# A change to a kernel

A Trainium2 kernel in Tile for eight cores. Each change is traced through the code before it is run; then its result is given, and at the end why.

## The inputs

From the reference program:

~~~python
D_MODEL = 1024
BATCH = 1
SEQ = 2048
DEPTH = 1
SB_HEAD_DIM = 64
SB_WIDTH = D_MODEL // 2
SB_HEADS = SB_WIDTH // SB_HEAD_DIM
GLA_HEADS = 4
GLA_WIDTH = D_MODEL - SB_WIDTH
GLA_DV = GLA_WIDTH // GLA_HEADS
GLA_DK = GLA_DV // 2
GLA_KEY_WIDTH = GLA_HEADS * GLA_DK
GLA_GATE_RANK = 16
GLA_GATE_NORMALIZER = 16.0
GLA_CHUNK = 64
Q_BLOCK = 128
D_FF = 2816
CONV_WIDTH = 3
EPS = 1e-6
IN_SPLITS = (SB_WIDTH, SB_WIDTH, SB_WIDTH,
             GLA_KEY_WIDTH, GLA_KEY_WIDTH, GLA_WIDTH,
             GLA_GATE_RANK, GLA_WIDTH)
IN_COLS = sum(IN_SPLITS)
kernel_name = "hybrid_stickbreak_gla_convffn"
_drawn_inputs = setup_float32
def setup_float32(seed: int = 0) -> dict:
    key = jax.random.key(0)
    ks = jax.random.split(key, 16)
    nrm = lambda k, shape, s: jax.random.normal(k, shape, dtype=jnp.float32) * s
    gain = lambda k, shape: 1.0 + 0.02 * jax.random.normal(k, shape, dtype=jnp.float32)
    return {
        "x": nrm(ks[0], (BATCH, SEQ, D_MODEL), 1.0),
        "attn_norm_g": gain(ks[1], (DEPTH, D_MODEL)),
        "w_in": nrm(ks[2], (DEPTH, D_MODEL, IN_COLS), D_MODEL ** -0.5),
        "w_gate_up": nrm(ks[3], (DEPTH, GLA_GATE_RANK, GLA_KEY_WIDTH), GLA_GATE_RANK ** -0.5),
        "b_gate_up": nrm(ks[4], (DEPTH, GLA_KEY_WIDTH), 0.1),
        "sb_out_g": gain(ks[5], (DEPTH, SB_WIDTH)),
        "gla_out_g": gain(ks[6], (DEPTH, GLA_WIDTH)),
        "w_out": nrm(ks[7], (DEPTH, D_MODEL, D_MODEL), D_MODEL ** -0.5),
        "ffn_norm_g": gain(ks[8], (DEPTH, D_MODEL)),
        "w_ffn_up": nrm(ks[9], (DEPTH, D_MODEL, 2 * D_FF), D_MODEL ** -0.5),
        "conv_w": nrm(ks[10], (DEPTH, CONV_WIDTH, 2 * D_FF), CONV_WIDTH ** -0.5),
        "conv_b": nrm(ks[11], (DEPTH, 2 * D_FF), 0.01),
        "w_ffn_down": nrm(ks[12], (DEPTH, D_FF, D_MODEL), D_FF ** -0.5),
        "final_norm_g": gain(ks[13], (D_MODEL,)),
    }
def setup_float32(seed=0):
    import zlib
    import numpy as np
    out = dict(_drawn_inputs(seed))
    spreads = {}
    factors = {'b_gate_up': 3.629,
     'sb_out_g': 4.625,
     'gla_out_g': 7.774,
     'ffn_norm_g': 4.874,
     'conv_b': 8.0,
     'final_norm_g': 2.743}
    for name, (base, spread) in spreads.items():
        noise = np.random.default_rng([zlib.crc32(name.encode()), seed]).standard_normal(out[name].shape)
        drawn = base * np.exp(spread * noise) if base else spread * noise
        out[name] = __import__('jax').numpy.asarray(drawn.astype(out[name].dtype))
    for name, factor in factors.items():
        out[name] = (out[name] * factor).astype(out[name].dtype)
    return out
def setup_inputs():
    return {k: jnp.asarray(v).astype(jnp.bfloat16) for k, v in setup_float32(0).items()}
~~~

## The kernel

This version passes the check below. Lines that stand in the diff are not repeated here, as marked.

~~~python
import numpy as np
import ml_dtypes
import concourse.bass as bass
from concourse import mybir
F32 = mybir.dt.float32
BF16 = mybir.dt.bfloat16
F16 = mybir.dt.float16
ALU = mybir.AluOpType
ACT = mybir.ActivationFunctionType
S = 2048
D = 1024
FF = 2816
NI = FF // 128
NA = 9
# ... lines 15 to 21 stand in the diff
    ident = np.eye(128, dtype=np.float32)
    u = np.arange(128)[:, None]
    s = np.arange(128)[None, :]
    strict = (u < s).astype(np.float32)
    gla = ((u <= s) & (u // 64 == s // 64)).astype(np.float32)
    lo = np.zeros((128, 128), np.float32)
    lo[:64, :] = 1.0
    ones = np.ones((128, 128), np.float32)
    gla4 = np.tile(gla, (1, 4))
    scan = np.tile((np.arange(512) % 64 != 0).astype(np.float32)[None, :], (128, 1))
# ... lines 32 to 41 stand in the diff
        nc.inline_tensor(ch, name="cst_h"),
        nc.inline_tensor(sel, name="cst_sel"),
    )
def kernel(tc, ins, outs):
    nc = tc.nc
    x = ins["x"]
    out = outs[0]
    pid = nc.partition_id()
    hh = pid // 2
    cb_d, ch_d, sel_d = _consts(nc)
    pers = tc.alloc_tile_pool(name="pers", bufs=1)
# ... lines 53 to 64 stand in the diff
    ones_b = cb[:, 384:512]
# ... lines 66 to 76 stand in the diff
    w_in = ins["w_in"]
# ... lines 78 to 140 stand in the diff
    lrT = p1.tile([16, 8, 128], BF16, name="lrT")
    nc.vector.tensor_copy(lrT[:], plr[:])
    pgw = psum([128, 8, 64], F32, "mm", 2)
# ... lines 144 to 170 stand in the diff
    def up_load(dst, i0, n, k, eng):
        return eng.dma_start(
            out=dst[:, k, :, :],
            in_=w_up[0, k * 128:(k + 1) * 128, :].rearrange("p (h c) -> p h c", h=2)[:, :, i0 * 128:(i0 + n) * 128],
        )
    gate_inst = None
    late = []
    stgA = p2.tile([88, 128], BF16, name="stgA")
    stgB = p2.tile([96, 128], BF16, name="stgB")
    nc.sync.dma_start(out=stgA[:], in_=ins["conv_w"][0, 0:2, :].rearrange("t (r p) -> (t r) p", p=128))
    nc.sync.dma_start(out=stgB[0:44, :], in_=ins["conv_w"][0, 2, :].rearrange("(r p) -> r p", p=128))
# ... lines 182 to 220 stand in the diff
        p = proj(256)
        xm = W.tile([128, 512], F32, name="xm", tag="xm", bufs=1)
        xr = W.tile([64, 512], F32, name="xr", tag="xr", bufs=1)
        nc.vector.tensor_scalar(xm[:], p[:], bgf[:], -40.0, ALU.add, ALU.max)
        nc.vector.tensor_scalar(xr[:], p[0:64, :], bgf[0:64, :], -40.0, ALU.add, ALU.min)
        ogs = W.tile([128, 512], BF16, name="ogs", tag="ogs", bufs=1)
        nc.vector.tensor_scalar(ogs[64:128, :], p[64:128, :], goutf[64:128, :], None, ALU.mult)
        nc.scalar.activation(xm[:], xm[:], ACT.Exp, scale=-1.0)
        nc.scalar.activation(xm[:], xm[:], ACT.Ln, bias=1.0)
        sig = W.tile([128, 512], BF16, name="sig", tag="sig", bufs=1)
        nc.scalar.activation(sig[64:128, :], xm[64:128, :], ACT.Exp, scale=-1.0)
        sog = W.tile([128, 512], BF16, name="sog", tag="sog", bufs=2)
        nc.vector.tensor_tensor(sog[64:128, :], ogs[64:128, :], sig[64:128, :], ALU.mult)
        nc.vector.scalar_tensor_tensor(xr[:], xr[:], 40.0, xm[0:64, :], ALU.add, ALU.subtract)
        bb = W.tile([64, 512], F32, name="bb", tag="bb", bufs=1)
        nc.vector.tensor_tensor_scan(bb[:], m_scan[0:64, :], xr[:], 0.0, ALU.mult, ALU.add)
        eb = W.tile([128, 512], F32, name="eb", tag="eb", bufs=1)
        nc.scalar.activation(eb[0:64, :], bb[:], ACT.Exp, scale=1.0 / 16)
        nc.scalar.activation(eb[64:128, :], bb[:], ACT.Exp, scale=-1.0 / 16)
        nc.vector.tensor_copy(dec[:, 8 * c:8 * c + 8], eb[0:64, 63:512:64])
        p = proj(128)
        nc.vector.scalar_tensor_tensor(qd[0:64, cs], p[0:64, :], 0.125, eb[0:64, :], ALU.mult, ALU.mult)
        nc.vector.tensor_tensor(kiT[0:64, cs], p[64:128, :], eb[64:128, :], ALU.mult)
# ... lines 244 to 266 stand in the diff
        pa = psum([128, 4, 128], F32, "g", 1)
        for t in range(4):
            b0 = c * 512 + t * 128
            nc.tensor.matmul(pa[:, t, :], kiT[:, b0:b0 + 128], qd[:, b0:b0 + 128], start=True, stop=True)
        am = W.tile([128, 4, 128], BF16, name="am", tag="am", bufs=1)
        nc.vector.tensor_tensor(am[:].rearrange("p a b -> p (a b)"), pa[:].rearrange("p a b -> p (a b)"), m_gla4, ALU.mult)
        po = psum([128, 512], F32, "g", 1)
        for t in range(4):
            nc.tensor.matmul(
                po[:, t * 128:(t + 1) * 128], vn[:, 4 * c + t, 64:192], am[:, t, :],
                start=(t == 0), stop=False, skip_group_check=True,
            )
            for a in range(2):
                n = 8 * c + 2 * t + a
                if n == 0:
                    continue
                q0 = t * 128 + a * 64
                nc.tensor.matmul(
                    po[:, q0:q0 + 64],
                    Pv[:, n, :, :].rearrange("p a b -> p (a b)"),
                    qd[:, c * 512 + q0:c * 512 + q0 + 64],
# ... lines 288 to 308 stand in the diff
                nc.vector.scalar_tensor_tensor(e[:, q0:q0 + 128], e[:, q0:q0 + 128], ECLAMP, m_strict, ALU.min, ALU.mult)
                if q0 + 128 < 512:
                    nc.vector.tensor_scalar(e[:, q0 + 128:], e[:, q0 + 128:], ECLAMP, None, ALU.min)
            else:
                nc.vector.tensor_scalar(e[:], e[:], ECLAMP, None, ALU.min)
            sp = W.tile([128, 512], F16, name="sp", tag="sp", bufs=3)
            nc.scalar.activation(sp[:, q0:], e[:, q0:], ACT.Ln, bias=1.0)
            L = psum([128, 512], F32, "L", 2)
            last = R is None
            nc.tensor.matmul(L[:, q0:], tri_h, sp[:, q0:], start=True, stop=last, skip_group_check=True)
            r0 = q0 + 128 if i >= 0 else 0
            if not last:
                nc.tensor.matmul(L[:, r0:], ones_h, R[:, r0:], start=False, stop=True, skip_group_check=True)
            if j > 0:
                Rn = W.tile([128, 512], F16, name="R", tag="R", bufs=3)
                if i >= 0:
                    nc.vector.tensor_copy(Rn[:, q0:q0 + 128], sp[:, q0:q0 + 128])
# ... lines 326 to 332 stand in the diff
            w = W.tile([128, 512], BF16, name="ww", tag="ww", bufs=3)
            nc.vector.tensor_tensor(w[:, q0:], e[:, q0:], g[:, q0:], ALU.mult)
            nc.tensor.matmul(
                pO[:, q0:], vn[:, j, 0:128], w[:, q0:], start=(j == 4 * c + 3), stop=(j == 0), skip_group_check=True
            )
        osq = W.tile([64, 512], BF16, name="osq", tag="osq", bufs=1)
        nc.scalar.activation(osq[:], pO[0:64, :], ACT.Square)
# ... lines 340 to 355 stand in the diff
            for k in range(8):
                late.append(up_load(wuA, 0, NA, k, nc.sync))
    for ld in late:
        tc.add_manual_dep(
# ... lines 360 to 394 stand in the diff
            out=wd[:, q * 11:(q + 1) * 11, :],
# ... lines 396 to 481 stand in the diff
    pers.release()
~~~

## The check

Each version is built for the chip and then run in the instruction-level simulator with its race detector on. The run must end, and the outputs must be finite and agree with the reference within bounds. A version can fail by a data race, a semaphore race, a deadlock, NaN or inf, wrong values, a read of memory that it has not written, or a refusal by the build. The simulator fills memory that was never written with NaN and refuses most reads of bytes that still belong to an earlier tile. Tile gives a tile its slot at its first write; tiles of one tag take their slots in the order in which the code first writes them, while other ready work may be reordered; a deadlock over slots is found when the kernel is built. The race detector takes semaphore waits and drains, with what follows from them, as order. Queue order serves between TensorE's matmuls and transposes, except in the row-tile case below; on another engine it does not order a compute instruction's write after an earlier compute instruction's read, whatever the distance. It also counts as data races, when nothing orders them, two engines on one PSUM bank and 32-partition quadrant, reads included; two matmuls from different row tiles of one tiling mode into one bank and quadrant; and two Pool instructions in which different Q7 cores both read or both write the same 16 partitions, the cores being counted from each operand's start partition. A wait on an engine's compute instruction covers its earlier compute instructions. Most reads of SBUF or PSUM bytes last written under another tensor's name are refused, padding included.

## Change 1, to the kernel above

~~~diff
--- before.py
+++ after.py
@@ -15,7 +15,8 @@
 EPS = 1e-6
 GROUPS = [list(range(8))]
 ECLAMP = 1e19
-TW = 258
+TW = 264
+NE = 6
 def input_shard_spec():
     return {}
 def _consts(nc):
@@ -32,10 +33,13 @@
     cb = np.concatenate([ident, strict, lo, ones, gla4, scan], 1).astype(ml_dtypes.bfloat16)
     tri = (u >= s).astype(np.float32)
     ch = np.concatenate([tri, ones], 1).astype(np.float16)
-    sel = np.zeros((8, 16, 2), np.float32)
-    for r in range(1, 8):
-        sel[r, 2 * r, 0] = 1.0
-        sel[r, 2 * r + 1, 1] = 1.0
+    sel = np.zeros((8, 22, 8), np.float32)
+    for r in range(8):
+        for j in range(2):
+            if r > 0:
+                sel[r, 2 * r + j, j] = 1.0
+            for c in range(1, 4):
+                sel[r, 14 + 2 * c + j, 2 * c + j] = 1.0
     sel = sel.astype(ml_dtypes.bfloat16)
     return (
         nc.inline_tensor(cb, name="cst_bf"),
@@ -53,12 +57,21 @@
     p2 = tc.alloc_tile_pool(name="p2", bufs=1)
     p1 = tc.alloc_tile_pool(name="p1", bufs=1, side="right")
     ps = tc.alloc_tile_pool(name="ps", bufs=1, space=bass.MemoryType.PSUM)
+    nc.scalar.preload_act_table_set("natural_log_exp_and_others")
+    cb = pers.tile([128, 1536], BF16, name="cb")
     xn = pers.tile([128, 2, D], BF16, name="xn")
-    for t in range(2):
-        eng = nc.sync if t == 0 else nc.scalar
-        eng.dma_start(out=xn[:, t, :], in_=x[0, bass.ds(pid * 256 + t * 128, 128), :])
-    cb = pers.tile([128, 1536], BF16, name="cb")
-    nc.sync.dma_start(out=cb[:], in_=cb_d[:, :])
+    def xload(c, eng):
+        eng.dma_start(
+            out=xn[(c % 2) * 64:(c % 2) * 64 + 64, c // 2, :],
+            in_=x[0, bass.ds(pid * 64 + c * 512, 64), :],
+        )
+    stg0 = p1.tile([8, 128], BF16, name="stg0")
+    xload(0, nc.sync)
+    xload(1, nc.scalar)
+    nc.sync.dma_start(out=cb[:, 0:128], in_=cb_d[:, 0:128])
+    nc.scalar.dma_start(out=stg0[:], in_=ins["attn_norm_g"][0, :].rearrange("(r p) -> r p", p=128))
+    xload(2, nc.sync)
+    xload(3, nc.scalar)
     ident = cb[:, 0:128]
     m_strict = cb[:, 128:256]
     ones_lo = cb[:, 256:384]
@@ -66,11 +79,8 @@
     m_gla4 = cb[:, 512:1024]
     m_scan = cb[:, 1024:1536]
     ch = pers.tile([128, 256], F16, name="ch")
-    nc.scalar.dma_start(out=ch[:], in_=ch_d[:, :])
     tri_h = ch[:, 0:128]
     ones_h = ch[:, 128:256]
-    stg0 = p1.tile([8, 128], BF16, name="stg0")
-    nc.sync.dma_start(out=stg0[:], in_=ins["attn_norm_g"][0, :].rearrange("(r p) -> r p", p=128))
     w1 = p1.tile([128, 8, 512], BF16, name="w1")
     wlr = p1.tile([128, 8, 16], BF16, name="wlr")
     wg = p1.tile([16, 64], BF16, name="wg")
@@ -78,63 +88,74 @@
     def wcol(dst, off, n, eng):
         eng.dma_start(out=dst, in_=w_in[0, :, bass.ds(off, n)].rearrange("(k p) c -> p k c", p=128))
     wcol(w1[:, :, 0:64], pid * 64, 64, nc.sync)
-    wcol(w1[:, :, 64:128], pid * 64 + 512, 64, nc.scalar)
+    wcol(w1[:, :, 64:128], pid * 64 + 512, 64, nc.sync)
+    wcol(w1[:, :, 384:448], pid * 64 + 1024, 64, nc.sync)
+    wcol(w1[:, :, 448:512], pid * 64 + 2048, 64, nc.sync)
     nc.sync.dma_start(out=wlr[:], in_=w_in[0, :, 2560:2576].rearrange("(k p) c -> p k c", p=128))
-    nc.scalar.dma_start(out=wg[:], in_=ins["w_gate_up"][0, :, bass.ds(hh * 64, 64)])
-    wcol(w1[:, :, 384:448], pid * 64 + 1024, 64, nc.sync)
-    wcol(w1[:, :, 128:192], hh * 64 + 1536, 64, nc.scalar)
+    nc.sync.dma_start(out=wg[:], in_=ins["w_gate_up"][0, :, bass.ds(hh * 64, 64)])
+    wcol(w1[:, :, 320:384], pid * 64 + 2576, 64, nc.sync)
+    wcol(w1[:, :, 128:192], hh * 64 + 1536, 64, nc.sync)
     wcol(w1[:, :, 192:256], hh * 64 + 1792, 64, nc.sync)
-    wcol(w1[:, :, 320:384], pid * 64 + 2576, 64, nc.scalar)
-    wcol(w1[:, :, 448:512], pid * 64 + 2048, 64, nc.sync)
+    nc.sync.dma_start(out=ch[:], in_=ch_d[:, :])
+    nc.sync.dma_start(out=cb[:, 128:1536], in_=cb_d[:, 128:1536])
     bgb = pers.tile([128, 1], BF16, name="bgb")
-    nc.vector.memset(bgb[:], 0.0)
+    gout = pers.tile([128, 1], BF16, name="gout")
     nc.sync.dma_start(out=bgb[0:64, :], in_=ins["b_gate_up"][0, bass.ds(hh * 64, 64)].rearrange("(p o) -> p o", o=1))
-    gout = pers.tile([128, 1], BF16, name="gout")
-    nc.scalar.dma_start(out=gout[0:64, :], in_=ins["sb_out_g"][0, bass.ds(pid * 64, 64)].rearrange("(p o) -> p o", o=1))
-    nc.scalar.dma_start(out=gout[64:128, :], in_=ins["gla_out_g"][0, bass.ds(pid * 64, 64)].rearrange("(p o) -> p o", o=1))
-    bgf = pers.tile([128, 1], F32, name="bgf")
-    nc.vector.tensor_copy(bgf[:], bgb[:])
-    goutf = pers.tile([128, 1], F32, name="goutf")
-    nc.vector.tensor_copy(goutf[:], gout[:])
-    nc.scalar.preload_act_table_set("natural_log_exp_and_others")
+    nc.sync.dma_start(out=gout[0:64, :], in_=ins["sb_out_g"][0, bass.ds(pid * 64, 64)].rearrange("(p o) -> p o", o=1))
+    nc.sync.dma_start(out=gout[64:128, :], in_=ins["gla_out_g"][0, bass.ds(pid * 64, 64)].rearrange("(p o) -> p o", o=1))
+    epst = pers.tile([128, 1], F32, name="epst")
+    nc.vector.memset(epst[:], EPS)
     def psum(shape, dt, tag, bufs):
         return ps.tile(shape, dt, name=tag, tag=tag, bufs=bufs)
+    hT = p1.tile([128, 4, 8, 64, 8], BF16, name="hT")
+    hown = p1.tile([128, 4, 64, 8], BF16, name="hown")
     g1 = p1.tile([128, 8], F32, name="g1")
-    pt = psum([128, 8], BF16, "mm", 2)
-    nc.tensor.transpose(pt[:], stg0[:], ident[0:8, 0:8])
-    nc.vector.tensor_copy(g1[:], pt[:])
-    hT = p1.tile([128, 8, 8, 256], BF16, name="hT")
-    hown = p1.tile([128, 8, 256], BF16, name="hown")
     for t in range(2):
         sq = p1.tile([128, D], BF16, name="sqx", tag="sqx", bufs=1)
         ssq = p1.tile([128, 1], F32, name="ssqx", tag="ssqx", bufs=2)
-        if t == 0:
+        if t == 1:
             nc.vector.scalar_tensor_tensor(sq[:], xn[:, t, :], 1.0, xn[:, t, :], ALU.mult, ALU.mult, accum_out=ssq[:])
         else:
             nc.scalar.activation(sq[:], xn[:, t, :], ACT.Square, accum_out=ssq[:])
         rs = p1.tile([128, 1], F32, name="rsx", tag="rsx", bufs=2)
-        epsb = p1.tile([128, 1], F32, name="epsb", tag="epsb", bufs=2)
-        nc.vector.tensor_scalar(epsb[:], ssq[:], 1.0 / D, EPS, ALU.mult, ALU.add)
-        nc.scalar.activation(rs[:], epsb[:], ACT.Ln)
+        nc.scalar.activation(rs[:], ssq[:], ACT.Ln, scale=1.0 / D, bias=epst[:])
         nc.scalar.activation(rs[:], rs[:], ACT.Exp, scale=-0.5)
+        if t == 0:
+            pt = psum([128, 8], BF16, "mm", 2)
+            nc.tensor.transpose(pt[:], stg0[:], ident[0:8, 0:8])
+            nc.vector.tensor_copy(g1[:], pt[:])
         xs = p1.tile([128, D], BF16, name="xs", tag="xs", bufs=2)
         nc.vector.tensor_scalar(xs[:], xn[:, t, :], rs[:], None, ALU.mult)
         pT = psum([128, 8, 128], BF16, "z", 2)
         for k in range(8):
             nc.tensor.transpose(pT[:, k, :], xs[:, k * 128:(k + 1) * 128], ident)
-        nc.vector.tensor_tensor(
-            hown[:, :, t * 128:(t + 1) * 128], pT[:], g1[:].unsqueeze(2).to_broadcast([128, 8, 128]), ALU.mult
-        )
-    def bcast(dst, src, **kw):
-        with tc.collective(replica_groups=GROUPS, shared_outs=[dst], sems=1) as cc:
-            (recv,) = cc.sems
-            inc = cc.remote_dma_broadcast_einops(dst, src, remote_sem=recv, **kw)
-            cc.wait_inc(recv, inc, acquire=[dst])
+        for c2 in range(2):
+            nc.vector.tensor_tensor(
+                hown[:, 2 * t + c2, :, :].rearrange("p t k -> p k t"),
+                pT[:, :, c2 * 64:c2 * 64 + 64],
+                g1[:].unsqueeze(2).to_broadcast([128, 8, 64]),
+                ALU.mult,
+            )
+    def bcast(pairs, **kw):
+        with tc.collective(replica_groups=GROUPS, shared_outs=[d for d, _ in pairs], sems=len(pairs)) as cc:
+            incs = [
+                cc.remote_dma_broadcast_einops(d, sr, remote_sem=sm, **kw)
+                for (d, sr), sm in zip(pairs, cc.sems)
+            ]
+            for (d, _), sm, inc in zip(pairs, cc.sems, incs):
+                cc.wait_inc(sm, inc, acquire=[d])
     bcast(
-        hT[:].rearrange("p r k t -> p r (k t)"),
-        hown[:].rearrange("p k t -> p (k t)"),
+        [
+            (hT[:, c].rearrange("p r t k -> p r (t k)"), hown[:, c].rearrange("p t k -> p (t k)"))
+            for c in range(4)
+        ],
         repeat="R p f -> S p R f",
     )
+    bgf = pers.tile([128, 1], F32, name="bgf")
+    nc.vector.tensor_copy(bgf[0:64, :], bgb[0:64, :])
+    nc.vector.memset(bgf[64:128, :], 0.0)
+    goutf = pers.tile([128, 1], F32, name="goutf")
+    nc.vector.tensor_copy(goutf[:], gout[:])
     plr = psum([16, 8, 128], BF16, "mm", 2)
     for k in range(8):
         nc.tensor.transpose(plr[:, k, :], wlr[:, k, :], ident)
@@ -144,27 +165,23 @@
     for k in range(8):
         nc.tensor.matmul(pgw[:, k, :], lrT[:, k, :], wg[:], start=True, stop=True)
     nc.vector.tensor_copy(w1[:, :, 256:320], pgw[:])
-    qT = p2.tile([128, S], BF16, name="qT")
+    qd = p2.tile([64, S], BF16, name="qd")
+    kiT = p2.tile([64, S], BF16, name="kiT")
+    kn = p2.tile([128, 16, 64], BF16, name="kn")
+    Pv = p2.tile([64, 32, 2, 64], BF16, name="Pv")
+    dec = p2.tile([64, 32], F32, name="dec")
+    qk = p2.tile([128, S], BF16, name="qk")
     kT = p2.tile([128, S], BF16, name="kT")
-    qd = p2.tile([128, S], BF16, name="qd")
-    kiT = p2.tile([128, S], BF16, name="kiT")
     vn = p2.tile([128, 16, 192], BF16, name="vn")
-    kn2 = p2.tile([128, 16, 2, 64], BF16, name="kn2")
-    Tall = p2.tile([64, 32, 64], F32, name="Tall")
-    Pv = p2.tile([128, 32, 2, 64], BF16, name="Pv")
-    dec = p2.tile([64, 32], F32, name="dec")
-    snd_g = p2.tile([128, 8, TW], BF16, name="snd_g")
-    snd_s = p2.tile([64, 8, TW], BF16, name="snd_s")
-    for tl in (qT, kT, qd, kiT):
-        nc.gpsimd.memset(tl[64:128, :], 0.0)
-    nc.gpsimd.memset(kn2[64:128, :, 0, :], 0.0)
-    nc.gpsimd.memset(kn2[0:64, :, 1, :], 0.0)
-    nc.gpsimd.memset(Pv[64:128, :, :, :], 0.0)
-    nc.gpsimd.memset(Pv[0:64, 0, :, :], 0.0)
-    nc.vector.memset(snd_g[:, 0, 0:2], 0.0)
-    nc.vector.memset(snd_s[:, 0, 0:2], 0.0)
+    snd_s = p2.tile([64, 4, 8, 66], BF16, name="snd_s")
+    nc.gpsimd.memset(kT[64:128, :], 0.0)
+    nc.gpsimd.memset(Pv[:, 0, :, :], 0.0)
     rcv_g = pers.tile([128, 8, TW], BF16, name="rcv_g")
     oT = pers.tile([128, 8, TW], BF16, name="oT")
+    snd_g = pers.tile([128, 8, 4, 66], BF16, name="snd_g")
+    x1 = pers.tile([128, 8, TW], BF16, name="x1")
+    nc.vector.memset(snd_g[:, 0, 0, 0:2], 0.0)
+    nc.vector.memset(snd_s[:, 0, 0, 0:2], 0.0)
     wo = pers.tile([128, 8, D], BF16, name="wo")
     wuA = pers.tile([128, 8, 2, NA * 128], BF16, name="wuA")
     w_up = ins["w_ffn_up"]
@@ -182,39 +199,99 @@
     nc.sync.dma_start(out=stgB[44:88, :], in_=ins["conv_b"][0, :].rearrange("(r p) -> r p", p=128))
     nc.sync.dma_start(out=stgB[88:96, :], in_=ins["ffn_norm_g"][0, :].rearrange("(r p) -> r p", p=128))
     cw = pers.tile([128, 184], F32, name="cw")
-    xh = pers.tile([16, D], BF16, name="xh")
+    xh = pers.tile([22, D], BF16, name="xh")
     nc.vector.memset(xh[0:2, :], 0.0)
-    nc.sync.dma_start(
-        out=xh[2:16, :],
-        in_=x[0, 254:2046, :].rearrange("(r q) d -> r q d", q=256)[:, 0:2, :],
-    )
-    sel = pers.tile([16, 2], BF16, name="sel")
-    nc.sync.dma_start(out=sel[:], in_=sel_d[bass.ds(pid, 1), :, :].rearrange("o a b -> (o a) b"))
+    for r in range(1, 8):
+        nc.scalar.dma_start(out=xh[2 * r:2 * r + 2, :], in_=x[0, r * 64 - 2:r * 64, :])
+    for c in range(1, 4):
+        nc.scalar.dma_start(out=xh[14 + 2 * c:16 + 2 * c, :], in_=x[0, bass.ds(pid * 64 + (c * 512 - 2), 2), :])
+    sel = pers.tile([22, 8], BF16, name="sel")
+    nc.scalar.dma_start(out=sel[:], in_=sel_d[bass.ds(pid, 1), :, :].rearrange("o a b -> (o a) b"))
     W = p2
     prevT = None
+    def exchange(chunks, with_gla):
+        pairs = [(oT[0:64, :, c * 66:(c + 1) * 66], snd_s[:, c]) for c in chunks]
+        if with_gla:
+            pairs.append((rcv_g[:], snd_g[:].rearrange("p s c t -> p s (c t)")))
+        bcast(pairs, rearrange="R p S f -> S p R f")
+    x1g = snd_g[:].rearrange("p s c t -> p s (c t)")
+    x1q = rcv_g
+    rfb = pers.tile([128, TW], BF16, name="rfb")
+    def gla_norm():
+        for h in range(4):
+            pg = psum([128, 512], F32, "g", 1)
+            for a in range(2):
+                nc.tensor.matmul(pg[:, 0:TW], ones_lo, rcv_g[:, 2 * h + a, :], start=(a == 0), stop=(a == 1))
+            rg = pers.tile([128, TW], F32, name="rg", tag="rg", bufs=1)
+            nc.scalar.activation(rg[64:128, :], pg[64:128, 0:TW], ACT.Ln, scale=1.0 / 128, bias=epst[64:128, :])
+            nc.scalar.activation(rg[64:128, :], rg[64:128, :], ACT.Exp, scale=-0.5)
+            for a in range(2):
+                nc.vector.tensor_tensor(oT[64:128, 2 * h + a, :], rcv_g[64:128, 2 * h + a, :], rg[64:128, :], ALU.mult)
+    def w_out(c0, n, mg, act, tags):
+        nt = n * 66
+        cols = slice(c0 * 66, c0 * 66 + nt)
+        for gi, m0 in enumerate(range(0, 8, mg)):
+            p = psum([128, 512], F32, tags[gi % len(tags)], 2)
+            for mi in range(mg):
+                ms = slice((m0 + mi) * 128, (m0 + mi + 1) * 128)
+                b0 = mi * nt
+                pv = p[:, b0:b0 + nt].rearrange("p (c t) -> p c t", t=66)
+                nc.tensor.matmul(
+                    pv[:, :, 0:2], xh[:, ms], sel[:, 2 * c0:2 * (c0 + n)].rearrange("p (c j) -> p c j", j=2),
+                    start=(mi == 0), stop=False, skip_group_check=True,
+                )
+                c = c0
+                while c < c0 + n:
+                    w = 2 if (c % 2 == 0 and c + 1 < c0 + n) else 1
+                    o0 = (c % 2) * 64
+                    nc.tensor.matmul(
+                        pv[:, c - c0:c - c0 + w, 2:66], xn[:, c // 2, ms], ident[:, o0:o0 + w * 64],
+                        start=False, stop=False, skip_group_check=True,
+                    )
+                    c += w
+                for r in range(8):
+                    nc.tensor.matmul(
+                        p[:, b0:b0 + nt], wo[:, r, ms], oT[:, r, cols], start=False, stop=(r == 7), skip_group_check=True
+                    )
+            pp = p[:, 0:mg * nt].rearrange("p (m t) -> p m t", m=mg)
+            nc.vector.tensor_copy(x1[:, m0:m0 + mg, cols], pp)
+            if act:
+                nc.scalar.activation(x1q[:, m0:m0 + mg, cols], pp, ACT.Square)
+                eng = nc.vector
+            else:
+                eng = nc.gpsimd
+                eng.tensor_tensor(x1q[:, m0:m0 + mg, cols], x1[:, m0:m0 + mg, cols], x1[:, m0:m0 + mg, cols], ALU.mult)
+            eng.tensor_tensor(
+                x1g[:, m0:m0 + mg, cols], x1[:, m0:m0 + mg, cols],
+                cw[:, 176 + m0:176 + m0 + mg].unsqueeze(2).to_broadcast([128, mg, nt]), ALU.mult,
+            )
+        p = psum([128, 512], F32, "g", 1)
+        for m in range(8):
+            nc.tensor.matmul(p[:, 0:nt], ones_b, x1q[:, m, cols], start=(m == 0), stop=(m == 7))
+        rf = pers.tile([128, TW], F32, name="rg", tag="rg", bufs=1)
+        nc.scalar.activation(rf[:, 0:nt], p[:, 0:nt], ACT.Ln, scale=1.0 / D, bias=epst[:])
+        nc.scalar.activation(rfb[:, cols], rf[:, 0:nt], ACT.Exp, scale=-0.5)
+        nc.vector.tensor_tensor(
+            x1g[:, :, cols], x1g[:, :, cols], rfb[:, cols].unsqueeze(1).to_broadcast([128, 8, nt]), ALU.mult
+        )
     for c in range(4):
         cs = slice(c * 512, (c + 1) * 512)
-        def rhs(k):
-            return hT[:, 2 * c:2 * c + 2, k, :]
+        hc = hT[:, c].rearrange("p r t k -> p (r t) k")
         def proj(col):
             p = psum([128, 512], F32, "mm", 2)
             for k in range(8):
-                nc.tensor.matmul(p[:], w1[:, k, col:col + 128], rhs(k), start=(k == 0), stop=(k == 7))
+                nc.tensor.matmul(p[:], w1[:, k, col:col + 128], hc[:, :, k], start=(k == 0), stop=(k == 7))
             return p
         p = proj(0)
-        i0 = nc.vector.tensor_copy(qT[0:64, cs], p[0:64, :])
-        if c == 0:
+        i0 = nc.vector.tensor_copy(qk[:, cs], p[:])
+        if c == 2:
             gate_inst = i0
         nc.vector.tensor_copy(kT[0:64, cs], p[64:128, :])
         p = psum([128, 4, 128], F32, "mm", 2)
         for t in range(4):
             for k in range(8):
                 nc.tensor.matmul(
-                    p[:, t, :],
-                    hT[:, 2 * c + t // 2, k, (t % 2) * 128:(t % 2) * 128 + 128],
-                    w1[:, k, 384:512],
-                    start=(k == 0),
-                    stop=(k == 7),
+                    p[:, t, :], hc[:, t * 128:(t + 1) * 128, k], w1[:, k, 384:512], start=(k == 0), stop=(k == 7)
                 )
         nc.vector.tensor_copy(vn[:, 4 * c:4 * c + 4, 0:128], p[:])
         nc.gpsimd.tensor_copy(vn[:, 4 * c:4 * c + 4, 128:192], vn[:, 4 * c:4 * c + 4, 64:128])
@@ -244,23 +321,28 @@
         pk = psum([128, 4, 64], BF16, "g", 1)
         for t in range(4):
             nc.tensor.transpose(pk[:, t, :], kiT[0:64, c * 512 + t * 128:c * 512 + (t + 1) * 128], ident[0:64, 0:64])
-        nc.vector.tensor_copy(kn2[0:64, 4 * c:4 * c + 4, 0, :], pk[0:64])
-        nc.vector.tensor_copy(kn2[64:128, 4 * c:4 * c + 4, 1, :], pk[64:128])
+        nc.vector.tensor_copy(kn[:, 4 * c:4 * c + 4, :], pk[:])
         pkv = psum([64, 8, 64], F32, "g", 1)
         for t in range(4):
             for a in range(2):
-                nc.tensor.matmul(pkv[:, 2 * t + a, :], kn2[:, 4 * c + t, a, :], vn[:, 4 * c + t, 64:128], start=True, stop=True)
+                hs = slice(64 * a, 64 * a + 64)
+                nc.tensor.matmul(
+                    pkv[:, 2 * t + a, :], kn[hs, 4 * c + t, :], vn[hs, 4 * c + t, 64:128], start=True, stop=True
+                )
+        Tc = W.tile([64, 8, 64], F32, name="Tc", tag="Tc", bufs=2)
         for n in range(8):
             g = 8 * c + n
             if g == 0:
-                nc.vector.tensor_copy(Tall[:, 0, :], pkv[:, 0, :])
+                nc.vector.tensor_copy(Tc[:, 0, :], pkv[:, 0, :])
             else:
-                nc.vector.scalar_tensor_tensor(Tall[:, g, :], Tall[:, g - 1, :], dec[:, g - 1:g], pkv[:, n, :], ALU.mult, ALU.add)
+                prv = Tc[:, n - 1, :] if n else prevT[:, 7, :]
+                nc.vector.scalar_tensor_tensor(Tc[:, n, :], prv, dec[:, g - 1:g], pkv[:, n, :], ALU.mult, ALU.add)
+        prevT = Tc
         n0 = 8 * c
         n1 = min(8 * c + 8, 31)
         nc.gpsimd.tensor_tensor(
-            Pv[0:64, n0 + 1:n1 + 1, :, :],
-            Tall[:, n0:n1, :].unsqueeze(2).to_broadcast([64, n1 - n0, 2, 64]),
+            Pv[:, n0 + 1:n1 + 1, :, :],
+            Tc[:, 0:n1 - n0, :].unsqueeze(2).to_broadcast([64, n1 - n0, 2, 64]),
             dec[:, n0:n1].unsqueeze(2).unsqueeze(3).to_broadcast([64, n1 - n0, 2, 64]),
             ALU.mult,
         )
@@ -288,21 +370,32 @@
                     start=False, stop=True, skip_group_check=True,
                 )
         nc.scalar.activation(
-            snd_g[0:64, 2 * c:2 * c + 2, 2:TW], po[0:64, :].rearrange("p (a b) -> p a b", a=2), ACT.Square
+            snd_g[0:64, :, c, 2:66], po[0:64, :].rearrange("p (a b) -> p a b", a=8), ACT.Square
         )
         nc.vector.tensor_tensor(
-            snd_g[64:128, 2 * c:2 * c + 2, 2:TW],
-            po[64:128, :].rearrange("p (a b) -> p a b", a=2),
-            sog[64:128, :].rearrange("p (a b) -> p a b", a=2),
+            snd_g[64:128, :, c, 2:66],
+            po[64:128, :].rearrange("p (a b) -> p a b", a=8),
+            sog[64:128, :].rearrange("p (a b) -> p a b", a=8),
             ALU.mult,
         )
+        nc.gpsimd.tensor_copy(snd_g[:, 1:8, c, 0:2], snd_g[:, 0:7, c, 64:66])
+        if c:
+            nc.gpsimd.tensor_copy(snd_g[:, 0, c, 0:2], snd_g[:, 7, c - 1, 64:66])
+        if c == 3:
+            exchange(range(3), True)
+        if c == 3:
+            p1.release()
+            p3 = tc.alloc_tile_pool(name="p3", bufs=1, side="right")
+            wuB = p3.tile([128, 8, 2, (NI - NA) * 128], BF16, name="wuB")
+            for k in range(8):
+                up_load(wuB, NA, NI - NA, k, nc.sync)
         pO = psum([128, 512], F32, "O", 1)
         R = None
         for j in range(4 * c + 3, -1, -1):
             i = j - 4 * c
             q0 = max(0, 128 * i)
             z = psum([128, 512], F32, "z", 2)
-            nc.tensor.matmul(z[:, q0:], kT[:, j * 128:(j + 1) * 128], qT[:, c * 512 + q0:(c + 1) * 512], start=True, stop=True)
+            nc.tensor.matmul(z[:, q0:], kT[:, j * 128:(j + 1) * 128], qk[:, c * 512 + q0:(c + 1) * 512], start=True, stop=True)
             e = W.tile([128, 512], BF16, name="e", tag="e", bufs=3)
             nc.scalar.activation(e[:, q0:], z[:, q0:], ACT.Exp, scale=0.125)
             if i >= 0:
@@ -326,7 +419,7 @@
                     if r0 < 512:
                         nc.vector.tensor_tensor(Rn[:, r0:], R[:, r0:], sp[:, r0:], ALU.add)
                 else:
-                    nc.vector.tensor_tensor(Rn[:], R[:], sp[:], ALU.add)
+                    nc.gpsimd.tensor_tensor(Rn[:], R[:], sp[:], ALU.add)
                 R = Rn
             g = W.tile([128, 512], BF16, name="gg", tag="gg", bufs=2)
             nc.scalar.activation(g[:, q0:], L[:, q0:], ACT.Exp, scale=-1.0)
@@ -340,16 +433,18 @@
         pss = psum([128, 512], F32, "g", 1)
         nc.tensor.matmul(pss[:], ones_lo[0:64, :], osq[:], start=True, stop=True)
         rso = W.tile([64, 512], F32, name="rso", tag="rso", bufs=1)
-        nc.vector.tensor_scalar(rso[:], pss[0:64, :], 1.0 / 64, EPS, ALU.mult, ALU.add)
-        nc.scalar.activation(rso[:], rso[:], ACT.Ln)
+        nc.scalar.activation(rso[:], pss[0:64, :], ACT.Ln, scale=1.0 / 64, bias=epst[0:64, :])
         nc.scalar.activation(rso[:], rso[:], ACT.Exp, scale=-0.5)
         nc.vector.scalar_tensor_tensor(
-            snd_s[:, 2 * c:2 * c + 2, 2:TW],
-            pO[0:64, :].rearrange("p (a b) -> p a b", a=2),
+            snd_s[:, c, :, 2:66],
+            pO[0:64, :].rearrange("p (a b) -> p a b", a=8),
             goutf[0:64, :],
-            rso[:].rearrange("p (a b) -> p a b", a=2),
+            rso[:].rearrange("p (a b) -> p a b", a=8),
             ALU.mult, ALU.mult,
         )
+        nc.vector.tensor_copy(snd_s[:, c, 1:8, 0:2], snd_s[:, c, 0:7, 64:66])
+        if c:
+            nc.vector.tensor_copy(snd_s[:, c, 0, 0:2], snd_s[:, c - 1, 7, 64:66])
         if c == 0:
             late.append(nc.sync.dma_start(out=wo[0:64, :, :], in_=ins["w_out"][0, 0:512, :].rearrange("(s p) d -> p s d", p=64)))
             late.append(nc.sync.dma_start(out=wo[64:128, :, :], in_=ins["w_out"][0, 512:1024, :].rearrange("(s p) d -> p s d", p=64)))
@@ -360,35 +455,55 @@
             ld.ins, gate_inst.ins.name,
             mybir.DependencyInfo(mybir.DependencyClass.Sync, mybir.DependencyReason.DATA), reason="late weights",
         )
-    nc.vector.tensor_copy(snd_g[:, 1:8, 0:2], snd_g[:, 0:7, 256:258])
-    bcast(rcv_g[:], snd_g[:], rearrange="R p S f -> S p R f")
-    for h in range(4):
-        pg = psum([128, 512], F32, "g", 1)
-        for a in range(2):
-            nc.tensor.matmul(pg[:, 0:TW], ones_lo, rcv_g[:, 2 * h + a, :], start=(a == 0), stop=(a == 1))
-        rg = W.tile([128, TW], F32, name="rg", tag="rg", bufs=2)
-        nc.vector.tensor_scalar(rg[64:128, :], pg[64:128, 0:TW], 1.0 / 128, EPS, ALU.mult, ALU.add)
-        nc.scalar.activation(rg[64:128, :], rg[64:128, :], ACT.Ln)
-        nc.scalar.activation(rg[64:128, :], rg[64:128, :], ACT.Exp, scale=-0.5)
-        for a in range(2):
-            nc.vector.tensor_tensor(oT[64:128, 2 * h + a, :], rcv_g[64:128, 2 * h + a, :], rg[64:128, :], ALU.mult)
     pw = psum([128, 96], BF16, "g", 1)
     nc.tensor.transpose(pw[:, 0:88], stgA[:], ident[0:88, 0:88])
     nc.vector.tensor_copy(cw[:, 0:88], pw[:, 0:88])
     pw = psum([128, 96], BF16, "g", 1)
     nc.tensor.transpose(pw[:], stgB[:], ident[0:96, 0:96])
     nc.vector.tensor_copy(cw[:, 88:184], pw[:])
-    nc.vector.tensor_copy(snd_s[:, 1:8, 0:2], snd_s[:, 0:7, 256:258])
-    bcast(oT[0:64, :, :], snd_s[:], rearrange="R p S f -> S p R f")
-    p1.release()
-    p3 = tc.alloc_tile_pool(name="p3", bufs=1, side="right")
-    wuB = p3.tile([128, 8, 2, (NI - NA) * 128], BF16, name="wuB")
-    for k in range(8):
-        up_load(wuB, NA, NI - NA, k, nc.sync)
+    gla_norm()
+    w_out(0, 3, 2, False, ["mm"])
+    exchange([3], False)
     p2.release()
     p4 = tc.alloc_tile_pool(name="p4", bufs=1)
-    ps.release()
-    ps = tc.alloc_tile_pool(name="ps2", bufs=1, space=bass.MemoryType.PSUM)
+    actT = p4.tile([128, NI, 256], BF16, name="actT")
+    def ffn_up(i, c0, n, tags):
+        nt = n * 66
+        cols = slice(c0 * 66, c0 * 66 + nt)
+        wt, ii = (wuA, i) if i < NA else (wuB, i - NA)
+        res = []
+        for hx in range(2):
+            f = hx * NI + i
+            p = psum([128, 512], F32, tags[(2 * i + hx) % len(tags)], 2)
+            for k in range(8):
+                nc.tensor.matmul(
+                    p[:, 0:nt], wt[:, k, hx, ii * 128:(ii + 1) * 128], x1g[:, k, cols], start=(k == 0), stop=(k == 7)
+                )
+            pv = p[:, 0:nt].rearrange("p (c t) -> p c t", t=66)
+            cv = p4.tile([128, 4, 64], F32, name="cv", tag="cv", bufs=3)
+            nc.scalar.activation(
+                cv[:, 0:n, :], pv[:, :, 2:66], ACT.Identity, bias=cw[:, 132 + f:133 + f], scale=cw[:, 88 + f:89 + f]
+            )
+            nc.vector.scalar_tensor_tensor(
+                cv[:, 0:n, :], pv[:, :, 1:65], cw[:, 44 + f:45 + f], cv[:, 0:n, :], ALU.mult, ALU.add
+            )
+            if hx == 0:
+                c2 = p4.tile([128, 4, 64], F32, name="c2", tag="c2", bufs=3)
+            else:
+                c2 = p4.tile([128, 4, 64], BF16, name="c3", tag="c3", bufs=3)
+            nc.vector.scalar_tensor_tensor(
+                c2[:, 0:n, :], pv[:, :, 0:64], cw[:, f:f + 1], cv[:, 0:n, :], ALU.mult, ALU.add
+            )
+            res.append(c2)
+        sl = p4.tile([128, 4, 64], BF16, name="sl", tag="sl", bufs=3)
+        nc.scalar.activation(sl[:, 0:n, :], res[0][:, 0:n, :], ACT.Silu)
+        nc.vector.tensor_tensor(
+            actT[:, i, c0 * 64:(c0 + n) * 64].rearrange("p (c t) -> p c t", t=64), sl[:, 0:n, :], res[1][:, 0:n, :], ALU.mult
+        )
+    with tc.high_priority():
+        w_out(3, 1, 4, True, ["z"])
+    for i in range(NE):
+        ffn_up(i, 0, 3, ["mm"])
     wd = p4.tile([128, NI, D], BF16, name="wd")
     for q in range(2):
         nc.sync.dma_start(
@@ -396,86 +511,51 @@
             in_=ins["w_ffn_down"][0, q * 1408:(q + 1) * 1408, :].rearrange("(i p) d -> p i d", p=128),
         )
     gfin = p4.tile([128, D], BF16, name="gfin")
-    nc.scalar.dma_start(out=gfin[:], in_=ins["final_norm_g"][:].unsqueeze(0).to_broadcast([128, D]))
-    x1 = p4.tile([128, 8, TW], BF16, name="x1")
-    x1g = p4.tile([128, 8, TW], BF16, name="x1g")
-    x1q = rcv_g
-    for m in range(8):
-        ms = slice(m * 128, (m + 1) * 128)
-        p = psum([128, 512], F32, "up", 4)
-        nc.tensor.matmul(p[:, 0:2], xh[:, ms], sel[:], start=True, stop=False, skip_group_check=True)
-        for t in range(2):
-            nc.tensor.matmul(p[:, 2 + t * 128:130 + t * 128], xn[:, t, ms], ident, start=False, stop=False, skip_group_check=True)
-        for r in range(8):
-            nc.tensor.matmul(p[:, 0:TW], wo[:, r, ms], oT[:, r, :], start=False, stop=(r == 7), skip_group_check=True)
-        nc.vector.tensor_copy(x1[:, m, :], p[:, 0:TW])
-        nc.scalar.activation(x1q[:, m, :], p[:, 0:TW], ACT.Square)
-        nc.vector.tensor_scalar(x1g[:, m, :], x1[:, m, :], cw[:, 176 + m:177 + m], None, ALU.mult)
-    p = psum([128, 512], F32, "up", 4)
-    for m in range(8):
-        nc.tensor.matmul(p[:, 0:TW], ones_b, x1q[:, m, :], start=(m == 0), stop=(m == 7))
-    rf = p4.tile([128, TW], F32, name="rf")
-    nc.vector.tensor_scalar(rf[:], p[:, 0:TW], 1.0 / D, EPS, ALU.mult, ALU.add)
-    nc.scalar.activation(rf[:], rf[:], ACT.Ln)
-    rfb = p4.tile([128, TW], BF16, name="rfb")
-    nc.scalar.activation(rfb[:], rf[:], ACT.Exp, scale=-0.5)
-    h2 = x1g
-    for m in range(8):
-        nc.vector.tensor_tensor(h2[:, m, :], x1g[:, m, :], rfb[:], ALU.mult)
-    actT = p4.tile([128, NI, 256], BF16, name="actT")
-    for i in range(NI):
-        wt, ii = (wuA, i) if i < NA else (wuB, i - NA)
-        res = []
-        for hx in range(2):
-            f = hx * NI + i
-            p = psum([128, 512], F32, "up", 4)
-            for k in range(8):
-                nc.tensor.matmul(p[:, 0:TW], wt[:, k, hx, ii * 128:(ii + 1) * 128], h2[:, k, :], start=(k == 0), stop=(k == 7))
-            cv = p4.tile([128, 256], F32, name="cv", tag="cv", bufs=3)
-            nc.scalar.activation(cv[:], p[:, 2:TW], ACT.Identity, bias=cw[:, 132 + f:133 + f], scale=cw[:, 88 + f:89 + f])
-            nc.vector.scalar_tensor_tensor(cv[:], p[:, 1:TW - 1], cw[:, 44 + f:45 + f], cv[:], ALU.mult, ALU.add)
-            if hx == 0:
-                c2 = p4.tile([128, 256], F32, name="c2", tag="c2", bufs=3)
-            else:
-                c2 = p4.tile([128, 256], BF16, name="c3", tag="c3", bufs=3)
-            nc.vector.scalar_tensor_tensor(c2[:], p[:, 0:TW - 2], cw[:, f:f + 1], cv[:], ALU.mult, ALU.add)
-            res.append(c2)
-        sl = p4.tile([128, 256], BF16, name="sl", tag="sl", bufs=3)
-        nc.scalar.activation(sl[:], res[0][:], ACT.Silu)
-        nc.vector.tensor_tensor(actT[:, i, :], sl[:], res[1][:], ALU.mult)
+    nc.sync.dma_start(out=gfin[:], in_=ins["final_norm_g"][:].unsqueeze(0).to_broadcast([128, D]))
+    for i in range(NE):
+        ffn_up(i, 3, 1, ["mm", "z", "L"])
+    for i in range(NE, NI):
+        ffn_up(i, 0, 4, ["mm", "z", "L"])
     p3.release()
     p5 = tc.alloc_tile_pool(name="p5", bufs=1, side="right")
     yb = p4.tile([128, 2, D], BF16, name="yb")
     nhalf = p4.tile([128, 1], F32, name="nhalf")
     nc.vector.memset(nhalf[:], -0.5)
     for t in range(2):
-        p = psum([128, D], F32, "dn", 2)
+        sqj = p4.tile([128, 512], BF16, name="sqj", tag="sqj", bufs=1)
+        s2 = p4.tile([128, 2], F32, name="s2", tag="s2", bufs=2)
+        pp = []
         for n2 in range(2):
+            p = psum([128, 512], F32, "z" if n2 == 0 else "L", 2)
+            pp.append(p)
             for m in range(4):
-                mm = 4 * n2 + m
-                nc.tensor.matmul(
-                    p[:, mm * 128:(mm + 1) * 128], x1[:, mm, 2 + t * 128:130 + t * 128], ident,
+                nc.tensor.matmul(
+                    p[:, m * 128:(m + 1) * 128],
+                    x1[:, 4 * n2 + m, t * 132:(t + 1) * 132].rearrange("p (c t) -> p c t", t=66)[:, :, 2:66],
+                    ident,
                     start=(m == 0), stop=False, skip_group_check=True,
                 )
             for i in range(NI):
                 nc.tensor.matmul(
-                    p[:, n2 * 512:(n2 + 1) * 512], actT[:, i, t * 128:(t + 1) * 128], wd[:, i, n2 * 512:(n2 + 1) * 512],
+                    p[:], actT[:, i, t * 128:(t + 1) * 128], wd[:, i, n2 * 512:(n2 + 1) * 512],
                     start=False, stop=(i == NI - 1), skip_group_check=True,
                 )
-        sqj = p4.tile([128, D], BF16, name="sqj", tag="sqj", bufs=1)
-        s2 = p4.tile([128, 2], F32, name="s2", tag="s2", bufs=2)
-        nc.scalar.activation(sqj[:, 0:512], p[:, 0:512], ACT.Square, accum_out=s2[:, 0:1])
-        nc.scalar.activation(sqj[:, 512:], p[:, 512:], ACT.Square, accum_out=s2[:, 1:2])
+            nc.scalar.activation(sqj[:], p[:], ACT.Square, accum_out=s2[:, n2:n2 + 1])
         rr = p4.tile([128, 1], F32, name="rr", tag="rr", bufs=2)
         nc.vector.tensor_tensor(rr[:], s2[:, 0:1], s2[:, 1:2], ALU.add)
         nc.vector.tensor_scalar(rr[:], rr[:], 1.0 / D, EPS, ALU.mult, ALU.add)
         nc.gpsimd.tensor_tensor(rr[:], rr[:], nhalf[:], ALU.pow)
-        nc.vector.scalar_tensor_tensor(yb[:, t, :], p[:], rr[:], gfin[:], ALU.mult, ALU.mult)
+        for n2 in range(2):
+            nc.vector.scalar_tensor_tensor(
+                yb[:, t, n2 * 512:(n2 + 1) * 512], pp[n2][:], rr[:], gfin[:, n2 * 512:(n2 + 1) * 512], ALU.mult, ALU.mult
+            )
         every = p5.tile([128, 8, D], BF16, name="every", tag="every", bufs=2)
-        bcast(every[:], yb[:, t, :], repeat="R p f -> S p R f")
-        nc.sync.dma_start(
-            out=out[0, :, :].rearrange("(r q p) d -> q p r d", q=2, p=128)[t], in_=every[:]
-        )
+        bcast([(every[:], yb[:, t, :])], repeat="R p f -> S p R f")
+        for c2 in range(2):
+            (nc.sync if c2 == 0 else nc.scalar).dma_start(
+                out=out[0, :, :].rearrange("(c r t) d -> c t r d", r=8, t=64)[2 * t + c2],
+                in_=every[c2 * 64:(c2 + 1) * 64, :, :],
+            )
     ps.release()
     p4.release()
     p5.release()
~~~

### Trace

1. Hunks in order.
- Constants: `TW` becomes 264 (four chunks of 66 columns), `NE = 6`, `sel` becomes `[8,22,8]`.
- Loads: tokens are dealt in four 64-row pieces per core. `cb` and `ch` load in parts, `bgf` fills its upper half itself, and `epst` is new.
- Norm and gather: `hT` becomes `[128,4,8,64,8]`, and `bcast` takes a list of pairs.
- Tiles: `qd`, `kiT` and `Pv` shrink to 64 partitions. `kn` replaces the zero-padded `kn2`. `qk` holds q and k. `snd_g` and `x1` move to `pers`.
- Helpers: `exchange`, `gla_norm` and `w_out` are new. `xh` has 22 rows.
- Chunk loop: `pkv` is fed from half-height operands, and `Tc` replaces `Tall`. At c == 3 an exchange runs, `p1` is released and `wuB` is loaded.
- Tail: `ffn_up` takes column ranges, PSUM tags mm, z and L are reused, and the output store is split by chunk.

2. Is `sel` consistent with `xh`? Rows 0:2 are zeroed. Rows 2r:2r+2 for r = 1..7 hold x rows 64r-2 and 64r-1, the two tokens before rank r's chunk 0. For c = 1..3, rows 14+2c (16, 18, 20) hold `pid * 64 + (c * 512 - 2)`, the two tokens before chunk c. `sel[r, 2 * r + j, j]` and `sel[r, 14 + 2 * c + j, 2 * c + j]` pick those same rows. All 22 rows are written before `w_out` reads them, so shapes and indices agree.

3. Does every new operand get written? `bgb` has only rows 0:64 loaded, and `bgf` copies only `bgb[0:64, :]` and sets 64:128 by memset. `gout` is loaded in both halves. `cb[:, 0:128]` and `cb[:, 128:1536]` together cover the tile. In `qk` all 128 rows come from `p[:]`. Rows 64:128 hold k, but `kT[64:128, :]` is zero, so those terms add finite zeros. `kn` is fully copied from `pk[:]`. `Pv[:, 0]` is cleared and the rest comes from `Pv[:, n0 + 1:n1 + 1]`. In `snd_g` and `snd_s`, columns 2:66 come from the chunk, and columns 0:2 come from the rank before. For rank 0 the halo comes from rank 7 of chunk c-1, or from the memset at c = 0. No unwritten byte shows up.

4. Does it fit in SBUF? The bytes per partition are as follows.
- `pers`: xn 4096, cb 3072, ch 512, four TW tiles at 4224 = 16896, wo 16384, wuA 36864, cw 736, xh 2048, rfb 528, rg 1056, and about 200 of small tiles: near 82390.
- `p2`, fixed: qd, kiT, qk and kT 16384, kn 2048, Pv 8192, dec 128, vn 6144, snd_s 4224, stgA and stgB 512, so 37632.
- `p2`, working tiles: xm, xr, bb, eb and rso 10240, ogs and sig 2048, sog 2048, Tc 4096, am and osq 2048, e, sp, R and ww 12288, gg 2048, so 34816. The pool is 72448.
- `p1`: hT 32768, w1 8192, hown 4096, xs 4096, sqx 2048, lrT 2048 and about 800 small: near 54050.

The sum is about 208890, against about 208 KiB, which leaves roughly 4 KiB. `wuB` is 8·2·1664·2 = 53248, below the `p1` it replaces. `p4` is near 72860 (wd 45056, actT 11264, the rest about 16540), which gives about 208500 beside `wuB`. It fits, narrowly.

5. Does PSUM fit? Tags mm 2, z 2, g 1, L 2 and O 1 make eight banks. `w_out` with n = 3 and mg = 2 spans 396 fp32 columns, and with n = 1 and mg = 4 it spans 264, both within 512. In each bank only the first matmul starts the group (`start=(mi == 0)`). Later columns find their bits clear and overwrite, the first idiom that the Trainium skill's PSUM page allows for groups on disjoint columns. The tail's `p` tiles are one bank each. This holds.

6. Now the `pkv` block. The old code multiplied `kn2[:, 4 * c + t, a, :]`, 128 partitions with the other half zeroed, so every matmul used the whole array height. The new code is
`hs = slice(64 * a, 64 * a + 64)` and
`pkv[:, 2 * t + a, :], kn[hs, 4 * c + t, :], vn[hs, 4 * c + t, 64:128]`.
For c = 0, t = 0:
- a = 0 has lhsT and rhs on partitions 0:64, K = 64, M = 64, output partitions 0:64, columns 0:64.
- a = 1 has operands on partitions 64:128, K = 64, M = 64, output partitions 0:64, columns 64:128.

The TensorE page of the Trainium skill takes the row of the tile position from where lhsT and rhs start in SBUF. So a = 0 is row tile 0 and a = 1 is row tile 64, both in the same 64-by-64 shape.

7. Do the two share a bank? `psum([64, 8, 64], F32, "g", 1)` is 8·64·4 = 2048 bytes, exactly one bank. Both outputs lie on partitions 0:64, quadrants 0 and 1. The columns differ, but the PSUM page says that TensorE writes from different row tiles into one bank and quadrant collide and that software must synchronise them.

8. Could something order them? Both are TensorE instructions, and no other engine's instruction stands between them in the loops over t and a. Both inputs, `kn` from one VectorE copy and `vn`, are ready before the first matmul. The only order left is queue order. The check accepts that between TensorE instructions except across row tiles, and Tile adds only queue order for such a pair. The columns being disjoint does not help, since the rule goes by bank and quadrant. The t loop repeats the pattern: at t = 1, a = 0 follows t = 0, a = 1, again across row tiles, through t = 3. All four chunks contain it. The pair is unordered on every schedule, and it is first met at c = 0, early in the run.

9. Do other shortened matmuls do this? `pa` uses `kiT` and `qd` from partition 0, and the `Pv` matmuls start at partition 0 with K = 64, so neither adds a second row tile. The `pk` transposes read `kiT[0:64, ...]` only. `pss` reads `ones_lo[0:64, :]`. `xh` with `sel` starts at partition 0. Only `pkv` alternates between 0 and 64.

10. Remaining places. The GpSimd operands `Rn`, `R`, `sp`, `x1` and `x1q` are all SBUF, so none touches PSUM. `exchange(range(3), True)` and `exchange([3], False)` fill disjoint `oT` columns, 0:198 and 198:264. `x1g` reuses the `snd_g` bytes under the same tensor name, so it reads no foreign data. The late loads hang on `gate_inst` at c == 2, but that copy needs none of those weights.

11. Weighing. No operand or space refusal was found, and the values would be right if the matmuls ran in sequence. The certain fault is the pair of K = 64 matmuls from row tiles 0 and 64 into the one `pkv` bank, on the same quadrants, with nothing but queue order between them. The forecast is that the race detector stops the run there.

Verdict before the run: it fails with a data race (chance of passing: 4 in 100).

### Result

The version was refused by the build.

~~~text
AssertionError: matmul: the stationary operand (lhsT) lowers to [[2112, 128], [66, 2], [1, 64]], which must be a [K, M] pattern with exactly one free dimension (got 3 dims including the partition dim); slice or rearrange lhsT so its free dims merge (the compiler back end: "RHS AP can only have one free dimension")
~~~

## Trying a fix

The refused operand is the tail's lhsT. `x1` has a row of 8·264 = 2112 elements over 128 partitions; `[:, :, 2:66]` on two 66-column chunks leaves [66, 2] and [1, 64]. Since 66 is not 64, they cannot merge into M = 128. The halo layout together with this slice set it off. A repair that keeps M = 128 must supply 128 contiguous tokens; one copy without halos does so and leaves full-height matmuls, while `p5` has room. The build stops before any run, so the fault of steps 6 to 8 is untested: `pkv` takes K = 64 matmuls from row tiles 0 and 64 into one bank and quadrants. Giving each row tile its own bank keeps the unpadded `kn`. The other strided stationary, `hc[:, ..., k]`, merges because 64·8 = 512 is the rank step.

~~~diff
--- before.py
+++ after.py
@@ -323,10 +323,10 @@
             nc.tensor.transpose(pk[:, t, :], kiT[0:64, c * 512 + t * 128:c * 512 + (t + 1) * 128], ident[0:64, 0:64])
         nc.vector.tensor_copy(kn[:, 4 * c:4 * c + 4, :], pk[:])
-        pkv = psum([64, 8, 64], F32, "g", 1)
+        pkv = [psum([64, 4, 64], F32, "g", 1), psum([64, 4, 64], F32, "mm", 2)]
         for t in range(4):
             for a in range(2):
                 hs = slice(64 * a, 64 * a + 64)
                 nc.tensor.matmul(
-                    pkv[:, 2 * t + a, :], kn[hs, 4 * c + t, :], vn[hs, 4 * c + t, 64:128], start=True, stop=True
+                    pkv[a][:, t, :], kn[hs, 4 * c + t, :], vn[hs, 4 * c + t, 64:128], start=True, stop=True
                 )
         Tc = W.tile([64, 8, 64], F32, name="Tc", tag="Tc", bufs=2)
@@ -334,8 +334,8 @@
             g = 8 * c + n
             if g == 0:
-                nc.vector.tensor_copy(Tc[:, 0, :], pkv[:, 0, :])
+                nc.vector.tensor_copy(Tc[:, 0, :], pkv[0][:, 0, :])
             else:
                 prv = Tc[:, n - 1, :] if n else prevT[:, 7, :]
-                nc.vector.scalar_tensor_tensor(Tc[:, n, :], prv, dec[:, g - 1:g], pkv[:, n, :], ALU.mult, ALU.add)
+                nc.vector.scalar_tensor_tensor(Tc[:, n, :], prv, dec[:, g - 1:g], pkv[n % 2][:, n // 2, :], ALU.mult, ALU.add)
         prevT = Tc
         n0 = 8 * c
@@ -519,4 +519,9 @@
     p3.release()
     p5 = tc.alloc_tile_pool(name="p5", bufs=1, side="right")
+    x1c = p5.tile([128, 8, 256], BF16, name="x1c")
+    nc.vector.tensor_copy(
+        x1c[:].rearrange("p m (c t) -> p m c t", t=64),
+        x1[:].rearrange("p m (c t) -> p m c t", t=66)[:, :, :, 2:66],
+    )
     yb = p4.tile([128, 2, D], BF16, name="yb")
     nhalf = p4.tile([128, 1], F32, name="nhalf")
@@ -532,5 +537,5 @@
                 nc.tensor.matmul(
                     p[:, m * 128:(m + 1) * 128],
-                    x1[:, 4 * n2 + m, t * 132:(t + 1) * 132].rearrange("p (c t) -> p c t", t=66)[:, :, 2:66],
+                    x1c[:, 4 * n2 + m, t * 128:(t + 1) * 128],
                     ident,
                     start=(m == 0), stop=False, skip_group_check=True,
~~~

The stationary operand becomes one run of 128 columns, and row tiles 0 and 64 write different banks. `x1c` adds 4096 bytes to the 32768 of `every`, below the 53248 of `wuB`. PSUM stays at eight banks: the second `pkv` tile takes an `mm` slot after `proj(128)` and is read before the next chunk needs it, so no slot cycle shows. The risk left is a hidden fault in the exchanges, the early weight loads or the SBUF total. Chance of passing: 72 in 100.

The patched version passed the check.

The pass confirms that the patched `lhsT` is accepted and that the two changes together are clean in the check; the patched version was not run on a chip. The patch cures the fault and gives up direct use of `x1` in the final matmuls, for one copy and 4096 bytes. The tokens did not have to be contiguous, as the text before the run has it: one free dimension with a constant positive step satisfies the message, as `hc[:, t * 128:(t + 1) * 128, k]` with its step of 8 shows. The split of `pkv` over two banks was not tested alone, so the run does not prove that it was needed. It holds one more `mm` slot in each chunk.

## Why change 1 failed

The deciding rule comes from the message: a stationary operand may have exactly one free dimension. Two free dims with counts above 1 merge only where the outer step equals the inner count times the inner step, and here it does not, whatever `t`, `n2` and `m` are. Before the change, `x1[:, mm, 2 + t * 128:130 + t * 128]` was one contiguous run, because the halo stood only once, at the front.

On a chip. The build refuses this version, so no program exists and nothing reaches a chip.

The trace in hindsight. Step 5 looked at the tail and counted banks only ("The tail's `p` tiles are one bank each"). No step lowered the new lhsT of the final matmuls. Step 11 then said "No operand or space refusal was found", with that operand unexamined. Apart from the failure, step 1 is wrong that `ch` loads in parts: only `cb` does, and `ch` comes in one transfer, `out=ch[:], in_=ch_d[:, :]`.

Steps 6 to 8 named a second hazard, the `pkv` pair from row tiles 0 and 64. The PSUM page of the Trainium skill supports it in the printed code, but the race detector was not run on this version, so it was not the first failure. The patched version puts each row tile in its own bank, and no run shows what the check says of the pair in one bank. Step 11 called it certain to stop the run without ruling out a build refusal, which comes before any run.

To carry over. When a change regroups columns or slices them anew, for example with 64 kept out of every 66, write out [step, count] for each matmul's lhsT that slices them and check that the free dims merge into one, before tracing races, which the detector can report only once the program is built.
